# A change to a kernel

A Trainium2 kernel in raw Bass. Each change is traced through the code before it is run; then its result is given, and at the end why.

## The inputs

From the reference program:

~~~python
D_MODEL = 1024
BATCH = 1
SEQ = 256
DEPTH = 1
MIX_WIDTH = D_MODEL
PLE_DIM = 256
DA_WIDTH = MIX_WIDTH // 2
DA_HEADS = 4
DA_V_DIM = DA_WIDTH // DA_HEADS
DA_HEAD_DIM = DA_V_DIM // 2
ROT_DIM = DA_HEAD_DIM // 4
ROPE_THETA = 500000.0
Q_BLOCK = 128
HG_WIDTH = MIX_WIDTH - DA_WIDTH
HG_HEADS = 4
HG_KEY_DIM = HG_WIDTH // HG_HEADS
HG_VAL_DIM = HG_WIDTH // HG_HEADS
CHUNK = 64
D_FF = 2816
CONV_WIDTH = 3
EPS = 1e-6
IN_SPLIT_SIZES = (
    DA_HEADS * 2 * DA_HEAD_DIM,
    DA_HEADS * 2 * DA_HEAD_DIM,
    DA_HEADS * DA_V_DIM,
    HG_HEADS * HG_KEY_DIM,
    HG_HEADS * HG_KEY_DIM,
    HG_HEADS * HG_KEY_DIM,
    HG_HEADS * HG_VAL_DIM,
    HG_HEADS * HG_VAL_DIM,
)
IN_COLS = sum(IN_SPLIT_SIZES)
IN_SPLIT_POINTS = tuple(int(c) for c in np.cumsum(IN_SPLIT_SIZES)[:-1])
HEAD_DIM = 64
FOX_HEADS = 8
DSA_HEADS = 8
IDX_HEADS = 8
IDX_DIM = 32
TOPK_MAX = 256
ROPE_FRACTION = 4
N_SUBLAYERS = 3
NORM_EPS = 1e-6
FOX_WIDTH = FOX_HEADS * HEAD_DIM
def setup_inputs(seed=0):
    out = dict(first_inputs(seed))
    for name, value in second_inputs(seed + 1).items():
        if name != "x":
            out[name + "_2"] = value
    return out
def setup_inputs(seed=0):
    import zlib
    import numpy as np
    out = dict(_drawn_inputs(seed))
    spreads = {}
    factors = {'lam_q1': 8.0,
     'lam_k2': 2.871,
     'hg_lb_gamma': 3.599,
     'hg_norm_g': 2.838,
     'ffn_conv_b': 5.91,
     'norm_ple_g': 7.328,
     'ada_b_2': 3.561,
     'norm_g_2': 4.03,
     'fox_f_bias_2': 64.0,
     'fox_qk_g_2': 8.0,
     'dsa_qk_g_2': 8.0}
    for name, (base, spread) in spreads.items():
        noise = np.random.default_rng([zlib.crc32(name.encode()), seed]).standard_normal(out[name].shape)
        drawn = base * np.exp(spread * noise) if base else spread * noise
        out[name] = jnp.asarray(drawn.astype(out[name].dtype))
    for name, factor in factors.items():
        out[name] = (out[name] * factor).astype(out[name].dtype)
    return out
~~~

## The kernel

This version passes the check below. Parts that the changes do not touch are left out, as marked.

~~~python
from contextlib import ExitStack
import numpy as np
import concourse.bass as bass
from concourse import mybir
ALU = mybir.AluOpType
ACT = mybir.ActivationFunctionType
F32 = mybir.dt.float32
F32R = mybir.dt.float32r
I32 = mybir.dt.int32
AXX = mybir.AxisListType.X
P = 128
S = 256
TT = S // P
D = 1024
# ... lines 15 to 22 stand in the diff
TOPK = S // 4
LAMBDA_INIT = 0.2
THETA = 500000.0
IN1, OUT1, FFN1, PLE, PGATE = 0, 16, 20, 53, 54
FFN2, IN2, BRANCH, OUT2, FFN3, CHUNKS = 58, 91, 110, 114, 118, 151
# ... lines 28 to 37 left out
ROWS_A = [("conv_w", 66), ("conv_b", 22), ("norm_mix", 8), ("norm_ffn", 8), ("norm_ple", 8),
# ... lines 39 to 46 left out
COL_A, NROW_A = offsets(ROWS_A)
# ... lines 48 to 59 left out
    for name, period, half in (("rotA", 64, 8), ("rotI", 32, 4)):
# ... lines 61 to 72 left out
    f_a = np.float32(THETA) ** (-np.arange(8, dtype=np.float32) / np.float32(8))
# ... lines 74 to 80 left out
def two_blocks(nc, A, out):
    with ExitStack() as ctx:
# ... lines 83 to 87 left out
        def sem(name):
            if name not in sems:
                sems[name] = ctx.enter_context(nc.semaphore(name))
            return sems[name]
# ... lines 92 to 94 left out
        adacc = sb("adacc", [512])
        xT = sb("xT", [KT, S])
        hh = sb("hh", [KT, S], F32R)
        hl = sb("hl", [KT, S], F32R)
        oh = sb("oh", [KT, S], F32R)
        ol = sb("ol", [KT, S], F32R)
# ... lines 101 to 106 left out
        modT = sb("modT", [72])
        gain2 = sb("gain2", [24])
        small = sb("small", [64])
        ones1k = sb("ones1k", [P])
        ones128 = sb("ones128", [P])
        ones = sb("ones", [P])
        rootv = sb("rootv", [S])
        rstd = sb("rstd", [S])
        nb = sb("nb", [KT, S])
# ... lines 116 to 122 left out
            def take(*shape):
                n = int(np.prod(shape))
                v = scr[:, at[0]:at[0] + n]
                at[0] += n
                assert at[0] <= SCR, at[0]
                if len(shape) == 2:
                    return v.rearrange("p (a b) -> p a b", b=shape[1])
                if len(shape) == 3:
                    return v.rearrange("p (a b c) -> p a b c", b=shape[1], c=shape[2])
                if len(shape) == 4:
                    return v.rearrange("p (a b c d) -> p a b c d", b=shape[1], c=shape[2], d=shape[3])
                return v
            return take
        psA = ps("psA", [4, 512])
        psX = ps("psX", [4, 512])
        psW = psX[:, 0:3, :]
        psS = psX[:, 3, :]
        accv = psA[:, :, :].rearrange("p a (b c) -> p (a b) c", b=2)
# ... lines 141 to 143 left out
        ident = cst("ident")
        rotA, rotI, mean64 = cst("rotA"), cst("rotI"), cst("mean64")
        def colA(name, k=0, n=1):
            return colsA[:, COL_A[name] + k:COL_A[name] + k + n]
# ... lines 148 to 153 stand in the diff
        foxg_q, dsag_q = small[:, 25:26], small[:, 26:27]
        lamt = small[:, 28:32]
        condT = small[:, 32:40]
        ffb = small[0:8, 40:41]
        gmx, gex = small[:, 41:49], small[:, 48:64]
        take = region()
        xtok = take(TT, D)
        ptok = take(TT, S)
        rowsA, rowsB = take(P), take(P)
# ... lines 163 to 166 left out
        take = region()
# ... lines 168 to 174 left out
        AT = lf.rearrange("p (t h) s -> p t h s", t=TT)
# ... lines 176 to 184 left out
        hn_of = at_qk[1].rearrange("p (h s) -> p h s", h=8)[:, 0:4]
        take = region()
# ... lines 187 to 192 stand in the diff
        dkT, ikT, iqT = take(S), take(S), take(2, S)
        dvt2, iwt = take(TT, 64), take(TT, 8)
        gaS, gbS = take(KT, S), take(KT, S)
# ... lines 196 to 207 left out
        def chunk_src(w, c0, cols=256):
            return w.rearrange("(k p) n -> p k n", p=P)[:, :, c0:c0 + cols]
        def kview(buf, k):
            return buf[:, :].rearrange("p (k n) -> p k n", k=k)
        sp_, pe_ = nc.sync, nc.tensor
        @block.sync
        def _(sp):
# ... lines 215 to 257 left out
            for j, name in enumerate(("lam_q1", "lam_k1", "lam_q2", "lam_k2")):
                sp.dma_start(lamr[:, j, :], A[name][0].partition_broadcast(P)).then_inc(sem("pos_loaded"), 16)
            sp.dma_start(ffb, A["fox_f_bias_2"].rearrange("a h -> h a")).then_inc(sem("pos_loaded"), 16)
            load(1, cols(1, A["w_in"][0], IN1_COLS[1][1]))
            sp.dma_start(ptok, A["p"][0, 0].rearrange("(t p) d -> p t d", p=P)).then_inc(sem("p_loaded"), 16)
            for j in range(2, 16):
                load(j, cols(j, A["w_in"][0], IN1_COLS[j][1]))
# ... lines 265 to 326 stand in the diff
                if what == "misc":
# ... lines 328 to 342 stand in the diff
                sp.dma_start(o_v[:, t, :], xtok[:, t, :]).then_inc(sem("stored"), 16)
            sp.wait_ge(sem("stored"), 32)
# ... lines 345 to 348 left out
        def _(act):
            a_ = nc.scalar
            def hi(b, i=0):
                if isinstance(i, int) and b + 3 * i >= CHUNKS:
                    return
                act.wait_ge(sem(f"raw{b % 3}"), raw_count(b, i))
# ... lines 355 to 371 stand in the diff
            act.wait_ge(sem("small_set"), 1)
# ... lines 373 to 379 stand in the diff
            a_.activation(trig[:, :, 1, :], red, ACT.Sin).then_inc(sem("act_set"), 1)
            a_.activation(kr, red, ACT.Abs).then_inc(sem("act_set"), 1)
            act.wait_ge(sem("act_set"), 2)
            a_.activation(trig[:, :, 0, :], kr, ACT.Sin, bias=halfpi, scale=-1.0).then_inc(sem("act_set"), 1)
            act.wait_ge(sem("cols_ready"), 1)
            a_.activation(condT, colB("c", 0, 8), ACT.Silu).then_inc(sem("act_set"), 1)
# ... lines 386 to 389 left out
            for j, (what, c0) in enumerate(IN1_COLS):
                hi(IN1 + j + 2)
                bank = psW[:, j % 3, :]
                half = (j % 2) * 2
                two = bank.rearrange("p (a s) -> p a s", a=2)
                act.wait_ge(sem("wt_used"), IN1 + j + 1)
# ... lines 396 to 431 left out
            for n in range(8):
# ... lines 433 to 436 left out
                for m in range(2):
                    a_.activation(da_p[n % 2][:, m, :], psX[:, 2 * (n % 2) + m, 0:256], ACT.Exp,
                                  bias=da_s[:, 16 + 2 * n + m:17 + 2 * n + m], scale=0.125,
# ... lines 440 to 448 left out
            def ffn(b, f):
                def gate(i):
                    if f == 0:
                        act.wait_ge(sem("conv_ready"), i + 1)
                    else:
# ... lines 454 to 466 stand in the diff
                    hidden_hi(i + 1)
                hi(b + 2)
                if f:
                    act.wait_ge(sem("actf_ready"), FSTEP * f)
                gate(0)
                hi(b + 3)
                hi(b + 4)
                hidden_hi(0)
# ... lines 475 to 496 stand in the diff
                    act.wait_ge(sem("in2_read_dve"), n)
                a_.activation(m_rt[:, 0:width], psS[:, 0:width], ACT.Sqrt, bias=eps).then_inc(sem("m_root"), 1)
            for j, (what, c0) in enumerate(IN2_COLS):
# ... lines 500 to 502 left out
                act.wait_ge(sem("wt_used"), IN2 + j + 1)
                bank = psW[:, j % 3, :]
# ... lines 505 to 528 left out
            def softmax_heads(tag, base):
# ... lines 530 to 542 left out
                for c in range(2):
                    act.wait_ge(sem(f"{tag}_pv"), 4 * c + 4)
                    dst = slice(4 * base + 2 * c, 4 * base + 2 * c + 2)
# ... lines 546 to 548 left out
            for qt in range(2):
# ... lines 550 to 553 left out
                a_.activation(reluv[:, 0:4 * w].rearrange("p (a b) -> p a b", a=4), psA[:, :, 0:w], ACT.Relu,
                              scale=scale_i).then_inc(sem("ix_relu"), 1)
            softmax_heads("dsa", 1)
            for c in range(2):
                hi(BRANCH + 2 * c + 2)
                hi(BRANCH + 2 * c + 3)
                for t in range(2):
                    act.wait_ge(sem("mg_ready"), 2 * c + t + 1)
                    k = 4 * c + 2 * t
# ... lines 563 to 569 stand in the diff
            a_.copy(xtok[:, 0, :], psA[:, 0:2, :].rearrange("p a b -> p (a b)")).then_inc(sem("out_ready"), 1)
            act.wait_ge(sem("out_tr"), 2)
            a_.copy(xtok[:, 1, :], psA[:, 2:4, :].rearrange("p a b -> p (a b)")).then_inc(sem("out_ready"), 1)
        @block.vector
        def _(dve):
            v_ = nc.vector
            chain = [0, 0, 0]
            def link(ins):
                chain[0] += 1
                ins.then_inc(sem("dve_link"), 1)
                dve.wait_ge(sem("dve_link"), chain[0] + chain[1] * chain[2])
            def lo(b, i=0):
                if isinstance(i, int) and b + 3 * i >= CHUNKS:
                    return
# ... lines 584 to 610 stand in the diff
            v_.tensor_copy(colsA[:, :], psS[:, 0:NROW_A])
            v_.tensor_copy(colsB[:, :], psS[:, P:P + NROW_B]).then_inc(sem("cols_ready"), 1)
            dve.wait_ge(sem("x_tr"), 1)
            v_.tensor_copy(xT[:, 0:4, :], accv[:, 0:4, :]).then_inc(sem("x_ready"), 1)
            dve.wait_ge(sem("x_copy"), 1)
            dve.wait_ge(sem("cols_ready"), 1)
# ... lines 617 to 623 stand in the diff
            v_.tensor_tensor(pTl[:, :, :], psW[:, 2, :].rearrange("p (k s) -> p k s", k=2), pTh[:, :, :].bitcast(F32),
                             ALU.subtract).then_inc(sem("p_lo"), 1)
# ... lines 626 to 641 left out
            c1 = 6.28125
# ... lines 643 to 669 left out
                    dve.wait_ge(sem("wt_used"), IN1 + j + 1)
# ... lines 671 to 811 left out
                dve.wait_ge(sem("wt_used"), OUT1 + j + 1)
                x = xT[:, 2 * j:2 * j + 2, :]
                v_.tensor_tensor(x, x, psW[:, j % 3, :].rearrange("p (a s) -> p a s", a=2), ALU.add).then_inc(sem("x_ready"), 1)
            gatep = psW[:, 0, :].rearrange("p (a s) -> p a s", a=2)
            upp = psW[:, 1, :].rearrange("p (a s) -> p a s", a=2)
            def conv(f, nb_, i, first):
                dve.wait_ge(sem("wt_used"), nb_ + 1 + 3 * i)
                if first:
                    dve.wait_ge(sem("ge_ready"), FSTEP * f + i + first)
                for t in range(2):
# ... lines 822 to 825 left out
                    ft = f_t[:, t, :]
                    link(v_.tensor_scalar(ft, gatep[:, t, :], tap(1), tap(3), ALU.mult, ALU.add))
# ... lines 828 to 924 stand in the diff
                dve.wait_ge(sem("pg_sig"), j + 1)
                dve.wait_ge(sem("wt_used"), PLE + 1)
                v = slice(2 * j, 2 * j + 2)
# ... lines 928 to 948 stand in the diff
                dve.wait_ge(sem("m_root"), n + 1)
                link(v_.reciprocal(m_rt[:, 0:w], m_rt[:, 0:w]))
                gain = {"fq": foxg_q, "fk": colB("foxg", 1), "dq": dsag_q, "misc": colB("dsag", 1)}[what]
                dst = {"fq": fqT, "fk": fkT, "dq": dqT}.get(what)
                dst = dkT if dst is None else dst[:, 2 * (n % 2):2 * (n % 2) + 2, :].rearrange("p a s -> p (a s)")
                v_.scalar_tensor_tensor(dst, psW[:, n % 3, 0:w], gain, m_rt[:, 0:w], ALU.mult, ALU.mult).then_inc(sem("in2_read_dve"), 1)
# ... lines 955 to 959 left out
                    dve.wait_ge(sem("wt_used"), IN2 + j + 1)
# ... lines 961 to 1028 left out
            for c in range(2):
                lo(BRANCH + 2 * c + 2)
                lo(BRANCH + 2 * c + 3)
                dve.wait_ge(sem("wt_used"), BRANCH + 2 * c + 2)
                for t in range(2):
# ... lines 1034 to 1040 left out
                        dve.wait_ge(sem("mg_lo"), 2 * c + t)
# ... lines 1042 to 1044 left out
                    v_.tensor_tensor(hl[:, k:k + 2, :], mg, hh[:, k:k + 2, :].bitcast(F32),
                                     ALU.subtract).then_inc(sem("mg_lo"), 1)
            for j in range(4):
                lo(OUT2 + j + 2)
                dve.wait_ge(sem("wt_used"), OUT2 + j + 1)
                for t in range(2):
# ... lines 1051 to 1057 stand in the diff
            def have(b, i=0):
                pe.wait_ge(sem("lo_ready"), b + 1 + 3 * i)
            def mm3(dst, ws, w, xh, xl, start, stop):
                wh, wl = (w(kview(b, ws[1])) for b in (whi[ws[0] % 3], wlo[ws[0] % 3]))
                pe.matmul(dst, wh, xh, start=start, stop=False, skip_group_check=True)
                pe.matmul(dst, wh, xl, start=False, stop=False, skip_group_check=True)
                return pe.matmul(dst, wl, xh, start=False, stop=stop, skip_group_check=True)
            def mm3t(dst, ws, w, xh, xl, start, stop):
                wh, wl = (w(kview(b, ws[1])) for b in (whi[ws[0] % 3], wlo[ws[0] % 3]))
                pe.matmul(dst, xh, wh, start=start, stop=False, skip_group_check=True)
                pe.matmul(dst, xh, wl, start=False, stop=False, skip_group_check=True)
# ... lines 1069 to 1080 stand in the diff
                for t in range(2):
                    for k in range(KT):
# ... lines 1083 to 1093 stand in the diff
                for t in range(TT):
# ... lines 1095 to 1105 stand in the diff
                    ins = pe.transpose(psW[:, 2, 256 * k + P * t:256 * k + P * t + P], ptok[:, t, P * k:P * k + P], ident)
            ins.then_inc(sem("p_tr"), 1)
# ... lines 1108 to 1188 left out
            for j in range(4):
                if j == 3:
                    pe.wait_ge(sem("x_ready"), 3)
                gemm(OUT1 + j, psW[:, j % 3, :], oh, ol)
            def down(b, i, f, first):
                have(b, i)
                pe.wait_ge(sem("flo_ready"), FSTEP * f + i + first)
                for o in range(KT):
# ... lines 1197 to 1258 stand in the diff
                if n:
                    pe.wait_ge(sem("m_root"), n)
                pe.matmul(psS[:, 0:w], mean64, m_sq[:, 0:w], start=True, stop=True).then_inc(sem("m_mean"), 1)
            for j, (what, c0) in enumerate(IN2_COLS):
                b = IN2 + j
                bank = psW[:, j % 3, :]
# ... lines 1265 to 1285 left out
                    ins.then_inc(sem("wt_used"), 1)
# ... lines 1287 to 1364 left out
            for j in range(4):
# ... lines 1366 to 1368 left out
                    pe.wait_ge(sem("mg_lo"), 2)
# ... lines 1370 to 1373 left out
                                  k == 0 and o % 2 == 0, k == 3)
                ins.then_inc(sem("wt_used"), 1)
# ... lines 1376 to 1385 stand in the diff
                                       xT[:, k, P * t:P * t + P], ident)
# ... lines 1387 to 1407 left out
~~~

## The check

Each version is built for the chip and then run in the instruction-level simulator with its race detector on. The run must end, and the outputs must be finite and agree with the reference within bounds. A version can fail by a data race, a semaphore race, a deadlock, NaN or inf, wrong values, a read of memory that it has not written, or a refusal by the build. The simulator fills memory that was never written with NaN and refuses most reads of bytes that still belong to an earlier tile.

## Change 1, to the kernel above

~~~diff
--- before.py
+++ after.py
@@ -15,8 +15,10 @@
 KT = D // P
 FF = 2816
 FSTEP = FF // 256
-ADA_UNITS = 14
-ADA_GROUPS = (9 * D - 256 * ADA_UNITS) // 512
+ADA_UNITS = FSTEP
+ADA_TAIL = (9 * D - 256 * FSTEP - 512 * FSTEP) // 256
+MOD_AT = [0, 2 * FSTEP, 6 * FSTEP, 9 * KT]
+X_IN, X_OUT1, X_FFN1, X_PGATE, X_FINAL, X_FFN2, X_OUT2, X_END = 0, 2, 6, 14, 18, 26, 34, 50
 EPS = 1e-6
 BIG = -1e30
 PICKED = -3e38
@@ -148,6 +150,7 @@
         def colB(name, k=0, n=1):
             return colsB[:, COL_B[name] + k:COL_B[name] + k + n]
         eps, zero, one, nlam = (small[:, i:i + 1] for i in range(4))
+        eps2 = small[:, 5:6]
         halfpi = small[:, 4:5]
         omlb, lb = small[:, 8:16], small[:, 16:24]
         subg = small[:, 24:25]
@@ -187,6 +190,7 @@
         f_t, f_g, f_a = take(2, S), take(2, S), take(2, S)
         f_s = take(2, 512)
         adar = [take(2048) for _ in range(2)]
+        nb2 = take(KT, S)
         take = region()
         fqT, fkT, dqT = take(4, S), take(4, S), take(4, S)
         fvt = take(TT, 512)
@@ -265,62 +269,56 @@
             for j in range(4):
                 load(OUT1 + j, cols(OUT1 + j, A["w_out"][0], 256 * j))
             adaw = A["ada_w_2"][0].rearrange("(k p) n -> p k n", p=P)
+            def ada(u, c0, r=0, cols=256, k0=0, ks=KT):
+                if not (isinstance(u, int) and u == 0):
+                    sp.wait_ge(sem(f"ada{r}_used"), u)
+                c = slice(c0, c0 + cols) if isinstance(c0, int) else bass.ds(c0, cols)
+                sp.dma_start(kview(adar[r], ks), adaw[:, k0:k0 + ks, c]).then_inc(sem(f"ada{r}_loaded"), 16)
             def ada_unit(u):
-                if not (isinstance(u, int) and u == 0):
-                    sp.wait_ge(sem("ada0_used"), u)
-                c0 = 256 * u if isinstance(u, int) else bass.ds(256 * u, 256)
-                src = adaw[:, :, 256 * u:256 * u + 256] if isinstance(u, int) else adaw[:, :, c0]
-                sp.dma_start(kview(adar[0], KT), src).then_inc(sem("ada0_loaded"), 16)
+                ada(u, 256 * u)
             def ada_group(g, r):
-                if r == 0:
-                    sp.wait_ge(sem("ada0_used"), ADA_UNITS + g)
-                elif not (isinstance(g, int) and g == 0):
-                    sp.wait_ge(sem("ada1_used"), g)
-                c0 = 256 * ADA_UNITS + 512 * g
-                src = adaw[:, 4 * r:4 * r + 4, c0:c0 + 512] if isinstance(g, int) else adaw[:, 4 * r:4 * r + 4, bass.ds(c0, 512)]
-                sp.dma_start(kview(adar[r], 4), src).then_inc(sem(f"ada{r}_loaded"), 16)
-            def ffn(b, w1, w3, w2, ada):
+                ada(g if r else g + ADA_UNITS, P * MOD_AT[1] + 512 * g, r, 512, 4 * r, 4)
+            def ada_tail(v):
+                ada(2 * FSTEP + v, P * MOD_AT[2] + 256 * v)
+            def ffn(b, w1, w3, w2, piece, peel):
                 load(b, cols(b, w1, 0))
                 load(b + 1, cols(b + 1, w3, 0))
-                if ada:
-                    ada(0, 0)
-                def step(i):
+                if peel > 1:
+                    sp.wait_ge(sem("x_ready"), X_OUT2 + 1)
+                    piece(0, 2)
+                def step(i, more=True):
                     for n, chunk in enumerate((coldyn(b + 2, w1, 256 * i + 256), coldyn(b + 3, w3, 256 * i + 256),
                                                rows2(b + 4, w2, 256 * i))):
                         load(b + 2 + n, chunk, i)
-                        if ada:
-                            ada(i, n + 1)
-                if ada:
-                    step(0)
-                    step(1)
-                with sp.Fori(2 if ada else 0, FSTEP - 2) as i:
+                        if more:
+                            piece(i, n)
+                step(0, False)
+                for i in range(1, peel):
                     step(i)
-                step(FSTEP - 2)
+                with sp.Fori(peel, FSTEP - 2) as i:
+                    step(i, peel == 1)
+                step(FSTEP - 2, peel == 1)
                 load(b + 32, rows2(b + 32, w2, 256 * (FSTEP - 1)))
-            sp.wait_ge(sem("x_ready"), 3)
-            def units(i, n):
-                if n == 3 and not (isinstance(i, int) and i < 2):
-                    ada_unit(i - 1)
-            def groups(i, n):
-                if isinstance(i, int) and i == 0:
-                    if n < 3:
-                        ada_unit(11 + n)
-                    else:
-                        ada_group(0, 0)
-                elif n >= 2 and not (isinstance(i, int) and i == 1):
-                    ada_group(i - 1, n - 2)
+            def unit(i, n):
+                if n == 2:
+                    ada_unit(i)
+            def group(i, n):
+                if n:
+                    ada_group(i, n - 1)
+            def tail(i, n):
+                if n == 2:
+                    ada_tail(i)
+            sp.wait_ge(sem("x_ready"), X_OUT1 + 1)
             ada_unit(0)
-            ffn(FFN1, A["w_ffn_gate"][0], A["w_ffn_up"][0], A["w_ffn_down"][0], units)
+            ffn(FFN1, A["w_ffn_gate"][0], A["w_ffn_up"][0], A["w_ffn_down"][0], unit, 1)
             load(PLE, [(kview(raw[PLE % 3], 2), A["w_ple"][0].rearrange("(k p) n -> p k n", p=P))])
-            ada_unit(9)
             for j in range(4):
                 load(PGATE + j, cols(PGATE + j, A["w_ple_gate"][0], 256 * j))
-                if j == 2:
-                    ada_unit(10)
+                if j == 0:
+                    ada_unit(FSTEP - 1)
+            ada_group(0, 0)
             ada_group(0, 1)
-            ffn(FFN2, *(A[f"ffn1_{w}_2"][0] for w in ("w1", "w3", "w2")), groups)
-            ada_group(9, 0)
-            ada_group(9, 1)
+            ffn(FFN2, *(A[f"ffn1_{w}_2"][0] for w in ("w1", "w3", "w2")), group, 1)
             wi = A["w_in_2"][0]
             for j, (what, c0) in enumerate(IN2_COLS):
                 n = IN2 + j
@@ -328,15 +326,14 @@
                     load(n, [(kview(raw[n % 3], KT)[:, :, at:at + w], chunk_src(wi, c, w)) for at, c, w in MISC[c0]])
                 else:
                     load(n, cols(n, wi, c0))
-                if j == 1:
-                    ada_group(10, 0)
-                    ada_group(10, 1)
+                if j < 2:
+                    ada_group(FSTEP - 1, j)
             for j in range(4):
                 w = A["w_br_fox_2" if j % 2 == 0 else "w_br_dsa_2"][0]
                 load(BRANCH + j, [(kview(raw[(BRANCH + j) % 3], 4), chunk_src(w, 512 * (j // 2), 512))])
             for j in range(4):
                 load(OUT2 + j, cols(OUT2 + j, A["w_out_2"][0], 256 * j))
-            ffn(FFN3, *(A[f"ffn2_{w}_2"][0] for w in ("w1", "w3", "w2")), None)
+            ffn(FFN3, *(A[f"ffn2_{w}_2"][0] for w in ("w1", "w3", "w2")), tail, ADA_TAIL)
             o_v = out[0].rearrange("(t p) d -> p t d", p=P)
             for t in range(TT):
                 sp.wait_ge(sem("out_ready"), t + 1)
@@ -355,17 +352,19 @@
                 if b >= RING:
                     act.wait_ge(sem("wt_used"), b - 2 + 3 * i)
                 a_.copy(whi[b % 3][:, :], raw[b % 3][:, :]).then_inc(sem("hi_ready"), 1)
-            def norm(m, need, p, shift):
-                act.wait_ge(sem("x_ready"), need)
-                for half in range(2):
-                    v = slice(4 * half, 4 * half + 4)
-                    a_.activation(nb[:, v, :], xT[:, v, :], ACT.Square).then_inc(sem("sq_ready"), 1)
+            def norm(m, need, shift):
+                for k in range(KT):
+                    act.wait_ge(sem("x_ready"), need(k))
+                    a_.activation(nb[:, k, :], xT[:, k, :], ACT.Square).then_inc(sem("sq_ready"), 1)
+                    if m == 3:
+                        a_.activation(nb2[:, k, :], xT[:, k, :], ACT.Square, scale=colA("final", k)).then_inc(sem("sq2_ready"), 1)
                 act.wait_ge(sem("mean_ready"), m + 1)
                 a_.activation(rootv[:, :], psS[:, 0:S], ACT.Sqrt, bias=eps).then_inc(sem("root_ready"), 1)
-                if p is None:
-                    return
+                if m == 3:
+                    act.wait_ge(sem("both_ready"), 1)
+                    a_.activation(f_t[:, 0, :], f_t[:, 0, :], ACT.Sqrt, bias=eps2).then_inc(sem("root2_ready"), 1)
                 for k in range(KT):
-                    act.wait_ge(sem("hs_ready"), KT * p + k + 1)
+                    act.wait_ge(sem("hs_ready"), KT * m + k + 1)
                     a_.activation(hh[:, k, :], nb[:, k, :], ACT.Identity,
                                   bias=shift(k)).then_inc(sem("hhi_ready"), 1)
             act.wait_ge(sem("x_tr"), 1)
@@ -373,7 +372,7 @@
             a_.copy(xT[:, 4:8, :], accv[:, 4:8, :]).then_inc(sem("x_copy"), 1)
             hi(0)
             hi(1)
-            norm(0, 2, 0, lambda k: zero)
+            norm(0, lambda k: 2, lambda k: zero)
             act.wait_ge(sem("p_tr"), 1)
             a_.copy(pTh[:, :, :], psW[:, 2, :].rearrange("p (k s) -> p k s", k=2)).then_inc(sem("p_hi"), 1)
             act.wait_ge(sem("reduced"), 1)
@@ -454,13 +453,18 @@
                         act.wait_ge(sem("wt_used"), b + 3 * i + (1 if isinstance(i, int) and i == 0 else 0))
                     a_.activation(f_g, f_t if f == 0 else psW[:, 0, :].rearrange("p (a s) -> p a s", a=2),
                                   ACT.Gelu if f == 0 else ACT.Silu).then_inc(sem("ge_ready"), 1)
-                def hidden_hi(i):
+                def hidden_hi(i, q=0):
                     act.wait_ge(sem("actf_ready"), FSTEP * f + i + 1)
-                    a_.copy(oh[:, 0:2, :], f_a).then_inc(sem("fhi_ready"), 1)
+                    a_.copy(oh[:, q:q + 2, :], f_a).then_inc(sem("fhi_ready"), 1)
                 def step(i):
                     hi(b + 5, i)
                     act.wait_ge(sem("actf_ready"), FSTEP * f + i + 1)
                     gate(i + 1)
+                    if isinstance(i, int):
+                        hidden_hi(i + 1, 2)
+                        hi(b + 6, i)
+                        hi(b + 7, i)
+                        return
                     hi(b + 6, i)
                     hi(b + 7, i)
                     act.wait_ge(sem("wt_used"), b + 5 + 3 * i)
@@ -475,22 +479,21 @@
                 with act.Fori(0, FSTEP - 2) as i:
                     step(i)
                 step(FSTEP - 2)
-            norm(1, 6, 1, lambda k: zero)
+            norm(1, lambda k: X_OUT1 + k // 2 + 1, lambda k: zero)
             a_.preload_act_table(ACT.Gelu)
             ffn(FFN1, 0)
-            norm(2, 8, 2, lambda k: zero)
+            norm(2, lambda k: X_FFN1 + k + 1, lambda k: zero)
             hi(PLE + 2)
             for j in range(4):
                 hi(PGATE + j + 2)
                 act.wait_ge(sem("wt_used"), PGATE + j + 1)
                 if j >= 2:
-                    act.wait_ge(sem("x_ready"), 8 + j - 1)
+                    act.wait_ge(sem("x_ready"), X_PGATE + j - 1)
                 a_.activation(f_s[:, j % 2, :], psW[:, j % 3, :], ACT.Sigmoid).then_inc(sem("pg_sig"), 1)
-            norm(3, 12, None, None)
-            norm(4, 20, 3, lambda k: modT[:, k:k + 1])
+            norm(3, lambda k: X_PGATE + k // 2 + 1, lambda k: modT[:, k:k + 1])
             a_.preload_act_table(ACT.Silu)
             ffn(FFN2, 1)
-            norm(5, 28, 4, lambda k: modT[:, 24 + k:25 + k])
+            norm(4, lambda k: X_FFN2 + k + 1, lambda k: modT[:, 24 + k:25 + k])
             def head_rms(n, width, post=None):
                 act.wait_ge(sem("m_mean"), n + 1)
                 if n:
@@ -563,7 +566,7 @@
                     a_.copy(hh[:, k:k + 2, :], mg).then_inc(sem("mg_hi"), 1)
             for j in range(4):
                 hi(OUT2 + j + 2)
-            norm(6, 36, 5, lambda k: modT[:, 48 + k:49 + k])
+            norm(5, lambda k: X_OUT2 + k + 1, lambda k: modT[:, 48 + k:49 + k])
             a_.preload_act_table(ACT.Silu)
             ffn(FFN3, 2)
             act.wait_ge(sem("out_tr"), 1)
@@ -584,27 +587,44 @@
                 dve.wait_ge(sem("hi_ready"), b + 1 + 3 * i)
                 v_.tensor_tensor(wlo[b % 3][:, :], raw[b % 3][:, :], whi[b % 3][:, :].bitcast(F32),
                                  ALU.subtract).then_inc(sem("lo_ready"), 1)
-            def norm(m, p, gain, shift):
+            def modulation(pieces, c0, c1):
+                dve.wait_ge(sem("ada_sum"), pieces)
+                link(v_.tensor_tensor(modT[:, c0:c1], psS[:, 256 + c0:256 + c1], colB("ada_b", c0, c1 - c0), ALU.add))
+            def gains(s):
+                link(v_.scalar_tensor_tensor(gain2[:, 8 * s:8 * s + 8], modT[:, 24 * s + 8:24 * s + 16], 1.0,
+                                             colB("norm_g", 8 * s, 8), ALU.add, ALU.mult))
+            def norm(m, gain, shift):
                 dve.wait_ge(sem("root_ready"), m + 1)
-                link(v_.reciprocal(rstd[:, :], rootv[:, :]))
+                if m == 3:
+                    v_.tensor_copy(f_g[:, 0, :], psS[:, 0:S]).then_inc(sem("mean_copy"), 1)
+                    dve.wait_ge(sem("mean_copy"), 1)
+                    dve.wait_ge(sem("mean2_ready"), 1)
+                    v_.scalar_tensor_tensor(f_t[:, 0, :], f_g[:, 0, :], eps, psW[:, 1, 0:S],
+                                            ALU.mult, ALU.add).then_inc(sem("both_ready"), 1)
+                    modulation(FSTEP, MOD_AT[0], MOD_AT[1])
+                    gains(0)
+                    link(v_.tensor_tensor(f_s[:, 0, 0:8], gain2[:, 0:8], colA("final", 0, 8), ALU.mult))
+                    dve.wait_ge(sem("root2_ready"), 1)
+                    link(v_.reciprocal(rstd[:, :], f_t[:, 0, :]))
+                else:
+                    link(v_.reciprocal(rstd[:, :], rootv[:, :]))
                 def low(k):
-                    dve.wait_ge(sem("hhi_ready"), KT * p + k + 1)
+                    dve.wait_ge(sem("hhi_ready"), KT * m + k + 1)
                     v_.scalar_tensor_tensor(hl[:, k, :], nb[:, k, :], shift(k), hh[:, k, :].bitcast(F32),
                                             ALU.add, ALU.subtract).then_inc(sem("hlo_ready"), 1)
                 for k in range(KT):
-                    dst, s = (nb, "hs_ready") if p is not None else (xT, "x_ready")
-                    v_.scalar_tensor_tensor(dst[:, k, :], xT[:, k, :], gain(k), rstd[:, :],
-                                            ALU.mult, ALU.mult).then_inc(sem(s), 1)
-                    if p is not None and k:
+                    v_.scalar_tensor_tensor(nb[:, k, :], xT[:, k, :], gain(k), rstd[:, :],
+                                            ALU.mult, ALU.mult).then_inc(sem("hs_ready"), 1)
+                    if k:
                         low(k - 1)
-                if p is not None:
-                    low(KT - 1)
+                low(KT - 1)
             v_.memset(ones1k[:, :], 1.0 / D)
             v_.memset(ones128[:, :], 1.0 / P)
             v_.memset(ones[:, :], 1.0)
             v_.memset(zero, 0.0)
             v_.memset(zeros[:, :], 0.0)
             v_.memset(one, 1.0)
+            v_.memset(eps2, EPS * EPS)
             v_.memset(halfpi, float(np.pi / 2))
             v_.memset(eps, EPS).then_inc(sem("small_set"), 1)
             dve.wait_ge(sem("cols_tr"), 1)
@@ -617,7 +637,7 @@
             v_.tensor_scalar(subg, colA("subln"), 1.0 - LAMBDA_INIT, None, ALU.mult).then_inc(sem("x_ready"), 1)
             lo(0)
             lo(1)
-            norm(0, 0, lambda k: colA("norm_mix", k), lambda k: zero)
+            norm(0, lambda k: colA("norm_mix", k), lambda k: zero)
             v_.tensor_scalar(foxg_q, colB("foxg"), 0.125, None, ALU.mult)
             v_.tensor_scalar(dsag_q, colB("dsag"), 0.125, None, ALU.mult)
             dve.wait_ge(sem("p_hi"), 1)
@@ -828,97 +848,91 @@
                     link(v_.scalar_tensor_tensor(ft[:, 1:S], gatep[:, t, 0:S - 1], tap(0), ft[:, 1:S], ALU.mult, ALU.add))
                     ins = v_.scalar_tensor_tensor(ft[:, 0:S - 1], gatep[:, t, 1:S], tap(2), ft[:, 0:S - 1], ALU.mult, ALU.add)
                 ins.then_inc(sem("conv_ready"), 1)
-            def ada_unit(u):
-                dve.wait_ge(sem("ada0_loaded"), 16 * u + 16)
-                if isinstance(u, int) and u == 0:
+            def ada_piece(u, r=0, ks=KT, group=None):
+                dve.wait_ge(sem(f"ada{r}_loaded"), 16 * (group if r else u) + 16)
+                if r:
+                    dve.wait_ge(sem("ada0_used"), u + 1)
+                elif isinstance(u, int) and u == 0:
                     dve.wait_ge(sem("act_set"), 4)
-                dve.wait_ge(sem("ada_sum"), u + 1)
-                w = kview(adar[0], KT)
-                for k in range(KT):
-                    if k == 0:
-                        ins = v_.tensor_scalar(adacc[:, 0:256], w[:, k, :], condT[:, k:k + 1], None, ALU.mult)
-                    else:
-                        ins = v_.scalar_tensor_tensor(adacc[:, 0:256], w[:, k, :], condT[:, k:k + 1], adacc[:, 0:256],
-                                                      ALU.mult, ALU.add)
-                    if k < KT - 1:
-                        link(ins)
-                ins.then_inc(sem("ada0_used"), 1)
-            def ada_part(g, r):
-                if r == 0:
-                    dve.wait_ge(sem("ada0_loaded"), 16 * (g + ADA_UNITS) + 16)
-                    dve.wait_ge(sem("ada_sum"), g + ADA_UNITS + 1)
                 else:
-                    dve.wait_ge(sem("ada1_loaded"), 16 * g + 16)
-                    dve.wait_ge(sem("ada0_used"), g + ADA_UNITS + 1)
-                w = kview(adar[r], 4)
-                for k in range(4):
+                    dve.wait_ge(sem("ada_sum"), u)
+                w, acc = kview(adar[r], ks), adacc[:, 0:2048 // ks]
+                for k in range(ks):
                     c = condT[:, 4 * r + k:4 * r + k + 1]
                     if r == 0 and k == 0:
-                        ins = v_.tensor_scalar(adacc[:, :], w[:, k, :], c, None, ALU.mult)
+                        ins = v_.tensor_scalar(acc, w[:, k, :], c, None, ALU.mult)
                     else:
-                        ins = v_.scalar_tensor_tensor(adacc[:, :], w[:, k, :], c, adacc[:, :], ALU.mult, ALU.add)
-                    if k < 3:
+                        ins = v_.scalar_tensor_tensor(acc, w[:, k, :], c, acc, ALU.mult, ALU.add)
+                    if k < ks - 1:
                         link(ins)
                 ins.then_inc(sem(f"ada{r}_used"), 1)
-            def modulation(pieces, c0, c1):
-                dve.wait_ge(sem("ada_sum"), pieces + 1)
-                link(v_.tensor_tensor(modT[:, c0:c1], psS[:, 256 + c0:256 + c1], colB("ada_b", c0, c1 - c0), ALU.add))
             def hidden(f, nb_, i, first):
                 dve.wait_ge(sem("wt_used"), nb_ + 1 + 3 * i)
                 dve.wait_ge(sem("ge_ready"), FSTEP * f + 1 + i + first)
                 if f > 0 or first:
                     dve.wait_ge(sem("flo_ready"), FSTEP * f + i + first)
                 v_.tensor_tensor(f_a, f_g, upp, ALU.mult).then_inc(sem("actf_ready"), 1)
-            def hidden_lo(f, i, first):
+            def hidden_lo(f, i, first, q=0):
                 dve.wait_ge(sem("fhi_ready"), FSTEP * f + 1 + i + first)
                 dve.wait_ge(sem("actf_ready"), FSTEP * f + 1 + i + first)
-                v_.tensor_tensor(ol[:, 0:2, :], f_a, oh[:, 0:2, :].bitcast(F32), ALU.subtract).then_inc(sem("flo_ready"), 1)
+                v_.tensor_tensor(ol[:, q:q + 2, :], f_a, oh[:, q:q + 2, :].bitcast(F32), ALU.subtract).then_inc(sem("flo_ready"), 1)
+            def piece(f, i, part):
+                if f == 0 and part:
+                    ada_piece(i + 1)
+                if f == 1:
+                    ada_piece(i + 1 + FSTEP, part, 4, i + 1)
+                if f == 2 and part and isinstance(i, int) and i + 1 < ADA_TAIL:
+                    ada_piece(i + 1 + 2 * FSTEP)
             def step(f, b, i):
+                last = isinstance(i, int) and i == FSTEP - 2
                 if f == 0:
                     conv(f, b + 2, i, 1)
                 lo(b + 5, i)
-                if f == 1:
-                    ada_part(i, 0)
+                piece(f, i, 0)
                 hidden(f, b + 3, i, 1)
+                if last:
+                    hidden_lo(f, i, 1, 2)
                 lo(b + 6, i)
-                if f == 0:
-                    ada_unit(i)
-                if f == 1:
-                    ada_part(i, 1)
+                piece(f, i, 1)
                 lo(b + 7, i)
-                hidden_lo(f, i, 1)
+                if not last:
+                    hidden_lo(f, i, 1)
             def ffn(b, f, gate):
                 lo(b + 2)
                 if f == 0:
                     conv(f, b, 0, 0)
+                piece(f, -1, 0)
                 lo(b + 3)
                 hidden(f, b + 1, 0, 0)
+                piece(f, -1, 1)
                 lo(b + 4)
                 hidden_lo(f, 0, 0)
+                peel = ADA_TAIL - 1 if f == 2 else 0
+                for i in range(peel):
+                    step(f, b, i)
                 links, start = [11, 6, 0][f], chain[0]
                 chain[1] = links
-                with dve.Fori(0, FSTEP - 2) as i:
+                with dve.Fori(peel, FSTEP - 2) as i:
                     chain[2] = i
                     step(f, b, i)
                 assert chain[0] - start == links, (chain[0] - start, links)
                 chain[0], chain[1], chain[2] = start + links * (FSTEP - 2), 0, 0
                 step(f, b, FSTEP - 2)
-                if f == 1:
-                    ada_part(10, 0)
-                    ada_part(10, 1)
-                    modulation(ADA_UNITS + ADA_GROUPS, 2 * ADA_UNITS, 72)
-                dve.wait_ge(sem("wt_used"), b + 33)
-                if gate is None:
-                    for c in range(2):
-                        x = xT[:, 4 * c:4 * c + 4, :]
-                        v_.tensor_tensor(x, x, accv[:, 4 * c:4 * c + 4, :], ALU.add).then_inc(sem("x_ready"), 1)
-                else:
-                    for k in range(KT):
-                        v_.scalar_tensor_tensor(xT[:, k, :], accv[:, k, :], gate(k), xT[:, k, :], ALU.mult,
-                                                ALU.add).then_inc(sem("x_ready"), 1)
-            norm(1, 1, lambda k: colA("norm_ffn", k), lambda k: zero)
+                if f:
+                    modulation((f + 1) * FSTEP if f == 1 else 2 * FSTEP + ADA_TAIL, MOD_AT[f], MOD_AT[f + 1])
+                    g = modT[:, 48 * f - 32:48 * f - 24]
+                    link(v_.tensor_scalar(g, g, 0.5, None, ALU.mult))
+                for k in range(KT):
+                    if k % 2 == 0:
+                        dve.wait_ge(sem("acc_done"), 3 * f + k // 2 + 1) if k < 6 else dve.wait_ge(sem("wt_used"), b + 33)
+                    if gate is None:
+                        ins = v_.tensor_tensor(xT[:, k, :], xT[:, k, :], accv[:, k, :], ALU.add)
+                    else:
+                        ins = v_.scalar_tensor_tensor(xT[:, k, :], accv[:, k, :], gate(k), xT[:, k, :], ALU.mult, ALU.add)
+                    ins.then_inc(sem("x_ready"), 1)
+            norm(1, lambda k: colA("norm_ffn", k), lambda k: zero)
             ffn(FFN1, 0, None)
-            norm(2, 2, lambda k: colA("norm_ple", k), lambda k: zero)
+            norm(2, lambda k: colA("norm_ple", k), lambda k: zero)
             lo(PLE + 2)
             for j in range(4):
                 lo(PGATE + j + 2)
@@ -928,21 +942,15 @@
                 sg = f_s[:, j % 2, :].rearrange("p (a s) -> p a s", a=2)
                 link(v_.tensor_tensor(sg, sg, accv[:, v, :], ALU.mult))
                 v_.tensor_tensor(xT[:, v, :], xT[:, v, :], sg, ALU.add).then_inc(sem("x_ready"), 1)
-                ada_unit(10 + j)
-            dve.wait_ge(sem("root_ready"), 4)
-            modulation(ADA_UNITS, 0, 2 * ADA_UNITS)
-            norm(3, None, lambda k: colA("final", k), None)
-            def gains(s):
-                v_.scalar_tensor_tensor(gain2[:, 8 * s:8 * s + 8], modT[:, 24 * s + 8:24 * s + 16], 1.0,
-                                        colB("norm_g", 8 * s, 8), ALU.add, ALU.mult)
-                gate = modT[:, 24 * s + 16:24 * s + 24]
-                link(v_.tensor_scalar(gate, gate, 1.0 if s == 1 else 0.5, None, ALU.mult))
-            gains(0)
-            norm(4, 3, lambda k: gain2[:, k:k + 1], lambda k: modT[:, k:k + 1])
+            norm(3, lambda k: f_s[:, 0, k:k + 1], lambda k: modT[:, k:k + 1])
+            link(v_.reciprocal(rstd[:, :], rootv[:, :]))
+            for k in range(KT):
+                v_.scalar_tensor_tensor(xT[:, k, :], xT[:, k, :], colA("final", k), rstd[:, :],
+                                        ALU.mult, ALU.mult).then_inc(sem("x_ready"), 1)
             ffn(FFN2, 1, lambda k: modT[:, 16 + k:17 + k])
             gains(1)
             gains(2)
-            norm(5, 4, lambda k: gain2[:, 8 + k:9 + k], lambda k: modT[:, 24 + k:25 + k])
+            norm(4, lambda k: gain2[:, 8 + k:9 + k], lambda k: modT[:, 24 + k:25 + k])
             def normed(n):
                 what = IN2_COLS[n][0]
                 w = 256 if what == "misc" else 512
@@ -1051,7 +1059,7 @@
                     k = 2 * j + t
                     v_.scalar_tensor_tensor(xT[:, k, :], psW[:, j % 3, 256 * t:256 * t + 256], modT[:, 40 + k:41 + k],
                                             xT[:, k, :], ALU.mult, ALU.add).then_inc(sem("x_ready"), 1)
-            norm(6, 5, lambda k: gain2[:, 16 + k:17 + k], lambda k: modT[:, 48 + k:49 + k])
+            norm(5, lambda k: gain2[:, 16 + k:17 + k], lambda k: modT[:, 48 + k:49 + k])
             ffn(FFN3, 2, lambda k: modT[:, 64 + k:65 + k])
         @block.tensor
         def _(pe):
@@ -1069,12 +1077,15 @@
                 return pe.matmul(dst, xl, wh, start=False, stop=stop, skip_group_check=True)
             def gemm(b, bank, xh, xl, i=0, first=None, done="wt_used"):
                 have(b, i)
-                for t in range(2):
-                    for k in range(KT):
-                        if first is not None and t == 0:
-                            pe.wait_ge(sem("hlo_ready"), KT * first + k + 1)
-                        ins = mm3(bank[:, 256 * t:256 * t + 256], (b, KT), lambda w: w[:, k, P * t:P * t + P],
-                                  xh[:, k, :], xl[:, k, :], k == 0, k == KT - 1)
+                order = [(t, k) for t in range(2) for k in range(KT)]
+                if first is not None:
+                    order = [(t, k) for k in range(KT) for t in range(2)]
+                for t, k in order:
+                    if first is not None and t == 0:
+                        pe.wait_ge(sem("hlo_ready"), KT * first + k + 1)
+                    start = k == 0 and (first is None or t == 0)
+                    ins = mm3(bank[:, 256 * t:256 * t + 256], (b, KT), lambda w: w[:, k, P * t:P * t + P],
+                              xh[:, k, :], xl[:, k, :], start, k == KT - 1)
                 ins.then_inc(sem(done), 1)
             def gemm_tok(b, bank):
                 have(b)
@@ -1083,11 +1094,16 @@
                         ins = mm3t(bank[:, 256 * t:256 * t + 256], (b, KT), lambda w: w[:, k, :],
                                    hh[:, k, P * t:P * t + P], hl[:, k, P * t:P * t + P], k == 0, k == KT - 1)
                 ins.then_inc(sem("wt_used"), 1)
-            def mean(m):
+            def mean(m, k, buf=None, bank=None):
+                if buf is None:
+                    pe.wait_ge(sem("sq_ready"), KT * m + k + 1)
+                    ins = pe.matmul(psS[:, 0:S], ones1k[:, :], nb[:, k, :], start=(k == 0), stop=(k == KT - 1),
+                                    skip_group_check=True)
+                    if k == KT - 1:
+                        ins.then_inc(sem("mean_ready"), 1)
+            def means(m):
                 for k in range(KT):
-                    pe.wait_ge(sem("sq_ready"), 2 * m + k // 4 + 1)
-                    ins = pe.matmul(psS[:, 0:S], ones1k[:, :], nb[:, k, :], start=(k == 0), stop=(k == KT - 1))
-                ins.then_inc(sem("mean_ready"), 1)
+                    mean(m, k)
             pe.wait_ge(sem("con_loaded"), 16)
             pe.wait_ge(sem("x_loaded"), 16)
             for k in range(KT):
@@ -1095,11 +1111,11 @@
                     ins = pe.transpose(accv[:, k, P * t:P * t + P], xtok[:, t, P * k:P * k + P], ident)
             ins.then_inc(sem("x_tr"), 1)
             pe.wait_ge(sem("small_loaded"), 16 * 16)
-            pe.transpose(psS[:, 0:NROW_A], rowsA[0:NROW_A, :], ident[0:NROW_A, 0:NROW_A]).then_inc(sem("ada_sum"), 1)
+            pe.transpose(psS[:, 0:NROW_A], rowsA[0:NROW_A, :], ident[0:NROW_A, 0:NROW_A])
             pe.transpose(psS[:, P:P + NROW_B], rowsB[0:NROW_B, :], ident[0:NROW_B, 0:NROW_B]).then_inc(sem("cols_tr"), 1)
             pe.wait_ge(sem("cols_ready"), 1)
             pe.wait_ge(sem("small_set"), 1)
-            mean(0)
+            means(0)
             pe.wait_ge(sem("p_loaded"), 16)
             for k in range(2):
                 for t in range(TT):
@@ -1197,62 +1213,75 @@
                     for k in range(2):
                         ins = mm3(accv[:, o, :], (b, 2), lambda w: w[:, k, P * o:P * o + P], oh[:, k, :], ol[:, k, :], False, False)
                 ins.then_inc(sem("wt_used"), 1)
-            def ada_sums(sem_used, u, n):
-                pe.wait_ge(sem(sem_used), (u if sem_used == "ada0_used" else u - ADA_UNITS) + 1)
-                c0 = 256 + (2 * u if n == 2 else 4 * u - 2 * ADA_UNITS)
+            def ada_sums(f, i):
+                if f == 1:
+                    pe.wait_ge(sem("ada1_used"), i + 1)
+                else:
+                    pe.wait_ge(sem("ada0_used"), f * FSTEP + i + 1)
+                n = 4 if f == 1 else 2
+                c0 = 256 + n * i + MOD_AT[f]
                 for k in range(n):
-                    dst = psS[:, c0 + k:c0 + k + 1] if isinstance(u, int) else psS[:, bass.ds(c0 + k, 1)]
+                    dst = psS[:, c0 + k:c0 + k + 1] if isinstance(i, int) else psS[:, bass.ds(c0 + k, 1)]
                     ins = pe.matmul(dst, adacc[:, P * k:P * k + P], ones[:, 0:1], start=True, stop=True,
                                     skip_group_check=True)
                 ins.then_inc(sem("ada_sum"), 1)
-            def ffn(b, f, norm_m, p, acc_free):
-                mean(norm_m)
+            def ffn(b, f, m, acc_free):
                 pe.wait_ge(sem(acc_free[0]), acc_free[1])
-                pe.wait_ge(sem("small_set"), 1)
                 for a in range(4):
                     pe.matmul(psA[:, a, :], zeros[:, :], zeros[:, 0:1].broadcast_to([P, 512]), start=True, stop=False, skip_group_check=True)
-                gemm(b, psW[:, 0, :], hh, hl, first=p)
+                gemm(b, psW[:, 0, :], hh, hl, first=m)
                 gemm(b + 1, psW[:, 1, :], hh, hl)
                 def step(i):
                     pe.wait_ge(sem("ge_ready" if f else "conv_ready"), FSTEP * f + i + 1)
                     gemm(b + 2, psW[:, 0, :], hh, hl, i)
-                    if not (isinstance(i, int) and i == 0):
-                        ada(i - 1)
+                    if f < 2 or (isinstance(i, int) and i < ADA_TAIL):
+                        ada_sums(f, i)
                     pe.wait_ge(sem("actf_ready"), FSTEP * f + i + 1)
                     gemm(b + 3, psW[:, 1, :], hh, hl, i)
                     down(b + 4, i, f, 1)
-                def ada(i):
-                    if f == 0:
-                        ada_sums("ada0_used", i, 2)
-                    if f == 1:
-                        ada_sums("ada1_used", i + ADA_UNITS, 4)
-                step(0)
-                with pe.Fori(1, FSTEP - 2) as i:
+                peel = ADA_TAIL if f == 2 else 0
+                for i in range(peel):
+                    step(i)
+                with pe.Fori(peel, FSTEP - 2) as i:
                     step(i)
                 step(FSTEP - 2)
-                down(b + 32, 0, f, 11)
-                ada(FSTEP - 2)
-                if f == 1:
-                    ada_sums("ada1_used", 10 + ADA_UNITS, 4)
-            ffn(FFN1, 0, 1, 1, ("da_of", 2))
-            pe.wait_ge(sem("x_ready"), 8)
+                if f < 2:
+                    ada_sums(f, FSTEP - 1)
+                have(b + 32)
+                pe.wait_ge(sem("flo_ready"), FSTEP * (f + 1))
+                for o in range(KT):
+                    for k in range(2):
+                        ins = mm3(accv[:, o, :], (b + 32, 2), lambda w: w[:, k, P * o:P * o + P], oh[:, 2 + k, :], ol[:, 2 + k, :],
+                                  False, k == 1)
+                    if o % 2:
+                        ins.then_inc(sem("acc_done" if o < KT - 1 else "wt_used"), 1)
+                    if o in (3, 5, 7) and f < 2:
+                        mean(2 * f + 2, o - 3)
+                        mean(2 * f + 2, o - 2)
+                if f < 2:
+                    mean(2 * f + 2, 6)
+                    mean(2 * f + 2, 7)
+            means(1)
+            ffn(FFN1, 0, 1, ("da_of", 2))
+            pe.wait_ge(sem("x_ready"), X_FFN1 + KT)
             have(PLE)
             for o in range(KT):
                 for k in range(2):
                     ins = mm3(accv[:, o, :], (PLE, 2), lambda w: w[:, k, P * o:P * o + P], pTh[:, k, :], pTl[:, k, :],
                               o % 2 == 0 and k == 0, k == 1)
             ins.then_inc(sem("wt_used"), 1)
-            mean(2)
             for j in range(4):
                 if j == 3:
                     pe.wait_ge(sem("pg_sig"), 1)
                 gemm(PGATE + j, psW[:, j % 3, :], hh, hl, first=2 if j == 0 else None)
-                if j:
-                    ada_sums("ada0_used", 9 + j, 2)
-            ada_sums("ada0_used", 13, 2)
-            mean(3)
-            ffn(FFN2, 1, 4, 3, ("x_ready", 12))
-            mean(5)
+            pe.wait_ge(sem("pg_sig"), 2)
+            for k in range(KT):
+                mean(3, k)
+            for k in range(KT):
+                pe.wait_ge(sem("sq2_ready"), k + 1)
+                ins = pe.matmul(psW[:, 1, 0:S], ones1k[:, :], nb2[:, k, :], start=(k == 0), stop=(k == KT - 1))
+            ins.then_inc(sem("mean2_ready"), 1)
+            ffn(FFN2, 1, 3, ("x_ready", X_PGATE + 4))
             def head_mean(n):
                 w = 256 if IN2_COLS[n][0] == "misc" else 512
                 pe.wait_ge(sem("m_sq"), n + 1)
@@ -1376,10 +1405,11 @@
             pe.wait_ge(sem("mg_lo"), 4)
             for j in range(4):
                 if j == 3:
-                    pe.wait_ge(sem("x_ready"), 30)
+                    pe.wait_ge(sem("x_ready"), X_OUT2 + 2)
                 gemm(OUT2 + j, psW[:, j % 3, :], hh, hl)
-            ffn(FFN3, 2, 6, 5, ("mg_lo", 4))
-            pe.wait_ge(sem("x_ready"), 44)
+            means(5)
+            ffn(FFN3, 2, 5, ("mg_lo", 4))
+            pe.wait_ge(sem("x_ready"), X_END)
             for t in range(TT):
                 for k in range(KT):
                     ins = pe.transpose(psA[:, 2 * t + k // 4, P * (k % 4):P * (k % 4) + P],
~~~

### Trace

1. Hunks in order.
   - Constants: `ADA_UNITS = 11`, `ADA_TAIL = (9216-2816-5632)//256 = 3`, `MOD_AT = [0,22,66,72]`, `X_*` thresholds for `x_ready`.
   - `eps2 = small[:, 5:6]`; new scratch `nb2`.
   - Sync: ada loads redistributed over FFN1 (11 units), FFN2 (11 groups), FFN3 (3 tails); semaphores `ada0/1_used`, `ada0/1_loaded`.
   - ACT: `norm` per k; `nb2`, `sq2_ready`, `both_ready`, `root2_ready`; last FFN step uses `oh[2:4]`.
   - DVE: `modulation`, `gains`, `norm(3)` fused; `ada_piece`; `acc_done`; final norm moved after `norm(3)`.
   - PE: `gemm` order, per-k `mean`, `ada_sums(f, i)`, last down with means in `psS`, `mean2_ready` in `psW[:, 1]`.

2. Constants of `x_ready`. Start 2; OUT1 gives 4 (6); FFN1 now 8, one per k (14); PGATE 4 (18); final 8 (26); FFN2 8 (34); OUT2 8 (42); FFN3 8 (50). These equal `X_FFN1=6, X_PGATE=14, X_FINAL=18, X_FFN2=26, X_OUT2=34, X_END=50`. `X_OUT2 + 2 = 36` for OUT2 j=3 means k=0,1 read bank 0. `hlo_ready`/`hs_ready` now use `KT*m`; the old p values 0..5 map onto m 0..5.

3. Space. `small` column 5 lies between `halfpi` (4) and `omlb` (8). The FFN region becomes 1536+1024+4096+2048 = 8704 floats. The attention region's printed takes already give 3072+1024+1024+144+4096 = 9360, so the `SCR` assertion holds if regions share a base, as the `region()` pattern suggests.

4. Is the algebra of the fused norm right? The final output is x·g·r with r² = 1/(ms+eps), so the next norm factor times it is x·g / sqrt(M2 + eps·ms + eps²). The code forms `f_g*eps + psW[:,1]`, then Sqrt with bias `eps2`, then multiplies by gain2·final. It agrees. `eps2` is memset before the `small_set` increment that ACT awaited.

5. Operands of the fused norm. `nb2` is written by ACT, `sq2_ready` reaches 8, and PE waits k+1 each. `psW[:,1]` last held PGATE j=1; `pe.wait_ge(sem("pg_sig"), 2)` follows that sigmoid's read. DVE reads it after `mean2_ready`; the next writer, `gemm(b+1, psW[:,1])`, comes after `hlo_ready` 32, later on DVE than `both_ready`. Two engines on bank `psS`: ACT's root read ends before `root_ready` 4, which DVE awaits; PE's next `psS` write awaits `ada1_used` 1, after DVE's `norm(3)`.

6. The reordered `gemm`. With `first`, k=0,t=0 alone starts. The Trainium skill says that a start clears the written bits of the whole 2 KiB bank, so the t=1 first matmul finds clear bits and overwrites, and later ones add. Sound.

7. Can another start break the split mean in `psS`? In the last down of FFN1, `ada_sums(0,10)` comes before mean(2,0); the down matmuls start nothing and lie in `psA`. Hence no start falls inside the group. The ada columns 256+ keep their data, since a start clears only bits.

8. Does DVE's `modulation` at the end of FFN2 collide with mean(4,0) in `psS`? mean(4,0) awaits `sq_ready` 33, needing ACT's Square after `x_ready` 27, which DVE increments after the linked modulation. Ordered. In FFN3 no mean runs there.

9. Ada counts, FFN1. DVE `ada_piece(0)` runs in the prelude and `ada_piece(i+1)` in step i, 11 in all. Sync: unit 0, units 1..8 in the loop, 9 in the peeled step, 10 after `load(PGATE)`. Trip 9: DVE needs unit 10 after `lo(b+6,9)` = chunk 53; sync issues chunk 54 after lo of chunk 51, done in step 8, then awaits `ada0_used` 10, also step 8. No cycle. `ada_sums(0,i)` awaits `ada0_used` i+1; `ada_piece(u)` awaits `ada_sum` u. First trip: piece 1 awaits sum 1, issued after `gemm(b+2,0)`, needing nothing later from DVE.

10. FFN2. Group g waits `ada0_used` 11+g, `ada1_used` g. Trip 5: sync loads b+17, b+18, then group(5,0) awaits 16, done in DVE step 3 before `lo(b+6,3)` = b+15, which load b+18 already needs. Group 10 follows chunks 91 and 92; chunk 91 needs lo of 88 (step 8). DVE in step 9 then proceeds. `modulation(22, 22, 66)` sees 22 sums.

11. FFN3. Tails use u=22,23,24; sync waits `x_ready` 35, reached after OUT2 j=0, for which only chunks through 116 need lo; chunks 118 and 119 are issued before it. Does this deadlock? Load 119 needs lo of 116, run by DVE in j=0 before `x_ready` 35. No. It also protects the aliased `adar`, because OUT2's gemm awaits `mg_lo`. PE peels i=0,1,2 with `ada0_used` 23..25; DVE pieces are in the prelude and peeled steps 0 and 1. `modulation(25, 66, 72)` matches.

12. Link counts: FFN1 loop 4+7 = 11; FFN2 3+3 = 6; FFN3 loop 0, its two peeled pieces being outside. The assertion holds.

13. Last step with `oh[2:4]`. ACT's `hidden_hi(10, 2)` awaits `actf_ready` 11f+11, which DVE's `hidden` gives after `lo(b+32)`; ACT did `hi(b+5, 9)` first. PE's down(b+31) reads `[0:2]` only, so the dropped `wt_used` wait is not needed. PE awaits `flo_ready` 11(f+1).

14. The overlapped tail. `acc_done` fires after o=1,3,5, each closing one `psA` bank, three per FFN; DVE waits 3f+1..3 and then `wt_used` b+33. PE at o=3 awaits squares 0 and 1, depending on o=1. Before its adds DVE needs `lo(b+34)`: hi awaits `wt_used` b+32, from down(b+31), earlier on PE. No cycle.

15. Gates and modulation ranges. Gate 16:24 is halved in FFN2 after columns 22..65 arrive; 64:72 in FFN3; 40:48 untouched, as before with factor 1. `norm(5)` uses 48:64, below 66. `rootv` still holds m=3 when the final `reciprocal` reads it; ACT overwrites it only in `norm(4)`. ACT's reads of `xT` precede `mean_ready`, so the in-place scale is safe.

16. Other moves. `nb` per-k squares in `norm(1)` start at `x_ready` 3, after OUT1's first gemm; lines that might use `nb` in attention are left out. The `small_set` wait dropped from PE's `ffn` remains before `means(0)`.

17. Weighing. No fault survives. The riskiest access is the mean built in `psS` during the last down beside the ada columns; `ada_sums(f, FSTEP - 1)` before it and the `x_ready` chain close it. The forecast is a pass, with residual doubt about the left-out lines.

Verdict before the run: it passes the check (chance of passing: 83 in 100).

### Result

The version passed the check.

## Why change 1 passed

A near version failed with a data race:

~~~text
PsumBankConflict: PSUM bank conflict (core 0): DVE READ(psA) and the earlier PE WRITE(psA) both use PSUM bank 0, partitions 0-31, and nothing orders them: the earlier instruction is PE instruction #2716 and engine DVE is only synchronized with PE instructions through #2710.
Prior Instruction I-4759 :  PE Matmult out=[dt.float32@psA_set+256:[[2048, 128], [1, 256]]] in=[dt.float32r@oh_set+768:[[2048, 128], [1, 256]], dt.float32r@wlo1_set+1152:[[2048, 128], [1, 128]]] start_tensor_calc=False stop_tensor_calc=True tile_size=(128, 128) tile_position=(0, 0)  update:S[acc_done]++1
[cut]
~~~

From that version to this one:

~~~diff
--- before.py
+++ after.py
@@ -924,5 +924,6 @@
                     link(v_.tensor_scalar(g, g, 0.5, None, ALU.mult))
                 for k in range(KT):
-                    dve.wait_ge(sem("acc_done") if k < KT - 1 else sem("wt_used"), 7 * f + k + 1 if k < KT - 1 else b + 33)
+                    if k % 2 == 0:
+                        dve.wait_ge(sem("acc_done"), 3 * f + k // 2 + 1) if k < 6 else dve.wait_ge(sem("wt_used"), b + 33)
                     if gate is None:
                         ins = v_.tensor_tensor(xT[:, k, :], xT[:, k, :], accv[:, k, :], ALU.add)
@@ -1253,6 +1254,8 @@
                         ins = mm3(accv[:, o, :], (b + 32, 2), lambda w: w[:, k, P * o:P * o + P], oh[:, 2 + k, :], ol[:, 2 + k, :],
                                   False, k == 1)
-                    ins.then_inc(sem("acc_done" if o < KT - 1 else "wt_used"), 1)
-                    if o >= 2 and f < 2:
+                    if o % 2:
+                        ins.then_inc(sem("acc_done" if o < KT - 1 else "wt_used"), 1)
+                    if o in (3, 5, 7) and f < 2:
+                        mean(2 * f + 2, o - 3)
                         mean(2 * f + 2, o - 2)
                 if f < 2:
~~~

The easiest place to break is the overlapped tail of each FFN, where DVE starts adding `accv[:, k, :]` into `xT` while PE is still finishing later output tiles.

`accv` is `psA` split as `"p a (b c) -> p (a b) c", b=2`, so tiles 0 and 1 share bank 0, tiles 2 and 3 bank 1, and so on. The Trainium skill's PSUM page states the rule: two engines may not use one bank and 32-partition quadrant at once, even at disjoint columns. The message applies the same rule.

In the near version `acc_done` fired after each of the first seven tiles and DVE waited `7 * f + k + 1`. Its message names a PE write at `psA_set+256`, which is tile o=1 in bank 0, against a DVE read of bank 0 synchronized only through PE #2710. The write is #2716: one tile is 2 × 3 = 6 matmuls, so DVE had waited for tile 0 alone. `wlo1` places it in FFN1 (52 % 3 = 1; the other tails use 90 and 150, both 0 modulo 3), and offset 1152 = 1024 + 128 is k=1 of tile o=1. The read is likely the add for k=0.

Here `if o % 2:` increments only when both tiles of a bank are done, and DVE waits `3 * f + k // 2 + 1` at even k, then `wt_used` at `b + 33` for the last bank. The mean for tile 0 moved from o=2 to o=3 accordingly, where the mean for tile 1 already stood.

On a chip. No chip run of this version is shown, and a pass in the simulator leaves that open.

The trace in hindsight. The forecast was right. Step 14 decided it: "each closing one `psA` bank" is exactly the line that the near version lacked. Step 17 ranked the `psS` mean as riskiest; the near run failed in `psA` instead.

Step 15 is false in "ACT's reads of `xT` precede `mean_ready`". In `norm(3)` the `nb2` Square of k=7 is issued after the `sq_ready` increment that releases the last mean, so `mean_ready` does not cover it. The in-place scale is held back by DVE's wait on `mean2_ready`, which needs `sq2_ready` 8.

Step 3 rested on regions sharing a base, and step 16 on left-out attention lines. The simulator's pass settles both for this check: the build found space, and no race over `nb` was reported.

To carry over. When another engine's reads are overlapped with the tail of a matmul accumulation, check that the count each read waits for covers every output tile still being written in its PSUM bank and 32-partition quadrant, not just one output tile in it.
